# A change to a kernel

A Trainium2 kernel in Tile. Each change is traced through the code before it is run; then its result is given, and at the end why.

## The inputs

From the reference program:

~~~python
D_MODEL = 1024
BATCH = 1
SEQ = 1024
DEPTH = 1
D_MIX = D_MODEL
D_POOL = D_MIX // 2
D_LRU = D_MIX - D_POOL
POOL_WINDOWS = (2, 4, 8, 16)
N_POOL_GROUPS = len(POOL_WINDOWS)
POOL_GROUP_WIDTH = D_POOL // N_POOL_GROUPS
LRU_HEADS = 8
LRU_BLOCK = D_LRU // LRU_HEADS
CONV_WIDTH = 4
LRU_C = 8.0
D_FF = 4 * D_MODEL
PLE_DIM = 256
RMS_EPS = 1e-6
D_IN_PROJ = D_POOL + D_LRU + D_LRU
MIX_WIDTH = D_MODEL
ATTN_WIDTH = MIX_WIDTH // 2
SSM_WIDTH = MIX_WIDTH - ATTN_WIDTH
HEAD_DIM = 64
N_HEADS = ATTN_WIDTH // HEAD_DIM
DILATED_BRANCHES = ((128, 1), (512, 4), (2048, 16))
BLOCK = 128
SSM_GROUP = 16
N_SSM_GROUPS = SSM_WIDTH // SSM_GROUP
STATE_DIM = 64
D_FF_2 = 2816
IN_WIDTH = 3 * ATTN_WIDTH + SSM_WIDTH
NORM_EPS = 1e-6
DT_MIN = 1e-3
DT_MAX = 1e-1
_drawn_inputs = setup_inputs
def setup_inputs(seed=0):
    out = dict(first_inputs(seed))
    for name, value in second_inputs(seed + 1).items():
        if name != "x":
            out[name + "_2"] = value
    return out
def setup_inputs(seed=0):
    import zlib
    import numpy as np
    out = dict(_drawn_inputs(seed))
    spreads = {}
    factors = {'pool_b': 5.984,
     'conv_b': 5.14,
     'gate_a_b': 62.697,
     'gate_x_b': 43.799,
     'norm_ple_g': 8.0,
     'b_ple_gate': 64.0,
     'a_re_2': 200.0,
     'b_glu_2': 25.201,
     'ffn2_post_g_2': 3.535,
     'a_im_2': 35.368,
     'log_dt_2': 42.384,
     'b_re_2': 48.152,
     'b_im_2': 49.736,
     'c_re_2': 48.632,
     'c_im_2': 49.256}
    for name, (base, spread) in spreads.items():
        noise = np.random.default_rng([zlib.crc32(name.encode()), seed]).standard_normal(out[name].shape)
        drawn = base * np.exp(spread * noise) if base else spread * noise
        out[name] = __import__('jax').numpy.asarray(drawn.astype(out[name].dtype))
    for name, factor in factors.items():
        out[name] = (out[name] * factor).astype(out[name].dtype)
    return out
~~~

## The kernel

This version passes the check below. Parts that the changes do not touch are left out, as marked.

~~~python
from contextlib import ExitStack
import numpy as np
import concourse.bass as bass
import concourse.bacc as bacc
import concourse.tile as tile
from concourse import mybir
from concourse.bass_utils import run_bass_kernel_spmd
from concourse.masks import make_identity
F32 = mybir.dt.float32
F32R = mybir.dt.float32r
I32 = mybir.dt.int32
AF = mybir.ActivationFunctionType
ALU = mybir.AluOpType
PSUM = bass.MemoryType.PSUM
DRAM = bass.MemoryType.DRAM
P = 128
S = 1024
D = 1024
NT = S // P
H = 512
EPS = 1e-6
WINDOWS = (2, 4, 8, 16)
NEG = -1.0e30
NW = 5
NF = 22
LN2_HI, LN2_LO = 0.693359375, -2.12194440e-4
MAGIC = 12582912.0
VECS = (("norm_mix_g", 8), ("norm_mlp_g", 8), ("norm_ple_g", 8), ("ffn1_pre_g_2", 8), ("mix_pre_g_2", 8),
        ("ffn2_pre_g_2", 8), ("pool_b", 4), ("pool_scale", 4), ("conv_w", 16), ("conv_b", 4),
        ("gate_a_b", 4), ("gate_x_b", 4), ("lru_L", 4), ("b_glu_2", 4))
COL = {}
for _name, _n in VECS:
    COL[_name] = sum(COL_N for _, COL_N in VECS[: len(COL)])
NVEC = sum(n for _, n in VECS)
def up_pieces(w, starts):
    k = w.shape[0] // P
    return np.stack([w[:, c : c + P].reshape(k, P, P).transpose(1, 0, 2).reshape(P, k * P) for c in starts])
def half_pieces(w, c0):
    return np.stack([w[r : r + 256, c0 : c0 + H].reshape(2, P, H).transpose(1, 0, 2).reshape(P, 2 * H)
                     for r in range(0, w.shape[0], 256)])
def row_pieces(w):
    return w.reshape(-1, P, D)
def layout(a):
# ... lines 44 to 84 left out
    lnc = np.where(cnt > 0, np.log(np.maximum(cnt, 1)), NEG)
    z["bias"] = np.stack([2.0 ** -(h + 1) * dist - lnc for h in range(8)]).astype(np.float32)
    return z
class Z:
    def __init__(self, m, gain, whole):
        self.m, self.gain, self.whole = m, gain, whole
        self.src, self.left = [None] * NT, [0, 1]
        self.tiles = [[], []]
        self.drain = None
    def put(self, t, x, r):
        xs = self.m.u("xs", tag="u" if self.whole or t < 4 else "s")
        self.m.nc.vector.tensor_scalar(out=xs, in0=x, scalar1=r, scalar2=None, op0=ALU.mult)
        self.src[t] = xs
    def __call__(self, m, k, sl):
        if self.whole:
            if len(self.tiles[m]) == k:
                self.tiles[m].append(self.m.u("zf", F32R))
            return self.tiles[m][k][:, sl]
        n = sl.start // H
        if not self.tiles[n]:
            self.tiles[n] = [self.m.u("z", F32R, [P, 2, H]) for _ in range(8)]
        return self.tiles[n][k][:, m, slice(sl.start - n * H, sl.stop - n * H, sl.step)]
    def settle(self):
        if self.drain:
            self.drain()
            self.drain = None
    def ready(self, half):
        if half not in self.left:
            return
        self.left.remove(half)
        nc = self.m.nc
        if half:
            self.settle()
        sl = slice(half * H, half * H + H)
        for k in range(8):
            pp = self.m.bank()
            for t in reversed(range(4 * half, 4 * half + 4)):
                nc.tensor.transpose(pp[:, t % 4 * P : (t % 4 + 1) * P], self.src[t][:, k * P : (k + 1) * P], self.m.idn)
            g = self.m.c(self.gain, k)
# ... lines 124 to 128 left out
class Model:
    def __init__(self, ctx, tc, a, out):
        self.tc, self.nc, self.a, self.out = tc, tc.nc, a, out
        pool = lambda n, b, **k: ctx.enter_context(tc.tile_pool(name=n, bufs=b, **k))
        self.pc = pool("c", 1)
        self.pu = pool("u", 24)
        self.pw = pool("w", NW)
        self.pr = pool("r", 2)
        self.pt = pool("t", 5)
        self.psm = pool("sm", 8)
        self.pd = pool("d", 1, space=DRAM)
        self.ps = pool("ps", 8, space=PSUM)
    def u(self, name, dt=F32, shape=None, tag="u"):
        n = {"u": 24, "x": 8, "s": 4, "g": 1, "dg": 1}[tag]
        return self.pu.tile(shape or [P, D], dt, name=name, tag=tag, bufs=n)
    def tmp(self, name, shape=None, dt=F32):
        return self.pt.tile(shape or [P, H], dt, name=name, tag="t")
    def sm(self, name, n=1):
        return self.psm.tile([P, n], F32, name=name, tag="s%d" % n, bufs=8 if n < 16 else 1)
    def bank(self, name="b"):
        return self.ps.tile([P, H], F32, name=name, tag="b")
    def consts(self):
        nc, a = self.nc, self.a
        self.idn = self.pc.tile([P, P], F32, name="idn")
        make_identity(nc, self.idn)
        self.mh = self.pc.tile([P, 1], F32, name="mh")
        nc.vector.memset(self.mh, -0.5)
        self.eps = self.pc.tile([P, 1], F32, name="eps")
        nc.vector.memset(self.eps, EPS)
        raw = self.tmp("vraw", [NVEC, P])
        nc.sync.dma_start(out=raw, in_=a["vecs"])
        pp = self.bank()
        nc.tensor.transpose(pp[:, :NVEC], raw, self.idn[:NVEC, :NVEC])
        self.cv = self.pc.tile([P, NVEC], F32, name="cv")
        nc.vector.tensor_copy(self.cv, pp[:, :NVEC])
    def c(self, name, k=0):
        j = COL[name] + k
        return self.cv[:, j : j + 1]
    def after(self, ins, first):
        self.tc.add_manual_dep(ins.ins, first.ins.name, mybir.DependencyInfo(
            mybir.DependencyClass.NoSync, mybir.DependencyReason.SCHED_ONLY), reason="after")
    def raw(self, src, shape=None, name="raw", tag="raw"):
        r = self.pr.tile([P] + (shape or [D]), F32, name=name, tag=tag)
        self.nc.sync.dma_start(out=r, in_=src)
        return r
    def plan(self):
        a = self.a
        q = []
        def add(name, which, k=None):
            for j in which:
                q.append((a[name][j], k))
# ... lines 180 to 189 left out
        def ffn(n):
            for j in range(NF // 2):
                if j > 1:
                    add("f%d_out" % n, (2 * j - 4, 2 * j - 3))
                for f in (2 * j, 2 * j + 1):
                    add("f%d_in" % n, (f, NF + f), 8)
            add("f%d_out" % n, range(NF - 4, NF))
# ... lines 197 to 203 left out
        ffn(2)
        self.queue, self.ahead, self.at = q, [], 0
    def fetch(self, src, k):
        nc = self.nc
        n = src.shape[-1]
        r = self.raw(src, [n])
        shape = [P, k, n // k] if k else [P, n]
        h = self.pw.tile(shape, F32R, name="wh", tag="wh")
        l = self.pw.tile(shape, F32R, name="wl", tag="wl")
        if k:
            r = r.rearrange("p (k f) -> p k f", k=k)
        nc.scalar.activation(h, r, AF.Copy)
        nc.gpsimd.tensor_tensor(l, r, h.bitcast(F32), op=ALU.subtract)
        return h, l
    def prefetch(self, n):
        while self.at < len(self.queue) and len(self.ahead) < n:
            self.ahead.append(self.fetch(*self.queue[self.at]))
            self.at += 1
    def take(self, m):
        self.prefetch(m)
        r, self.ahead = self.ahead[:m], self.ahead[m:]
        self.prefetch(NW - m)
        return r
    def squares(self, src):
        ss = self.sm("ss")
        junk = self.tmp("junk", [P, D], mybir.dt.bfloat16)
        self.nc.scalar.activation(junk, src, AF.Square, accum_out=ss)
        return ss
    def root(self, src):
        ss, r = self.squares(src), self.sm("r")
        self.nc.scalar.activation(r, ss, AF.Sqrt, scale=1.0 / D, bias=self.eps)
        return ss, r
    def inv(self, s):
        v = self.nc.vector
        ss, r = s
        n = self.sm("n")
        v.tensor_scalar(out=ss, in0=ss, scalar1=1.0 / D, scalar2=EPS, op0=ALU.mult, op1=ALU.add)
        v.reciprocal(r, r)
        v.scalar_tensor_tensor(out=n, in0=r, scalar=r, in1=ss, op0=ALU.mult, op1=ALU.mult)
        v.tensor_scalar(out=n, in0=n, scalar1=-0.5, scalar2=1.5, op0=ALU.mult, op1=ALU.add)
        v.tensor_tensor(r, r, n, op=ALU.mult)
        return r
    def rstd(self, src):
        nc = self.nc
        ss, v, r = self.squares(src), self.sm("v"), self.sm("r")
        nc.gpsimd.tensor_scalar(out=v, in0=ss, scalar1=1.0 / D, scalar2=EPS, op0=ALU.mult, op1=ALU.add)
        nc.gpsimd.tensor_tensor(r, v, self.mh, op=ALU.pow)
        return r
    def follow(self, gain, *stages, whole=False):
        state = {}
        z = Z(self, gain, whole) if gain else None
        n = len(stages)
        def step(k, t, *args):
            state[t] = stages[k](t, *(args if k == 0 else (state[t],)))
            if k == n - 1 and gain:
                z.put(t, *state[t])
        def done(t, *args):
            step(0, t, *args)
            for k in range(1, n):
                if k <= t < NT - 1:
                    step(k, t - k)
        def drain():
            for t in range(NT - 1, NT - 1 + n):
                for k in range(1, n):
                    if 0 <= t - k < NT:
                        step(k, t - k)
# ... lines 270 to 272 left out
    def ups_first(self, pieces, z, use):
        nc = self.nc
        for n in range(2):
            z.ready(n)
            sl = slice(n * H, n * H + H)
            for i, (wh, wl) in enumerate(pieces):
                pp = self.bank()
                for k in range(8):
                    nc.tensor.matmul(pp, wh[:, k, :], z(0, k, sl), start=k == 0, stop=False)
                    nc.tensor.matmul(pp, wh[:, k, :], z(1, k, sl), start=False, stop=False)
                    nc.tensor.matmul(pp, wl[:, k, :], z(0, k, sl), start=False, stop=k == 7)
                use(i, n, pp)
    def ups(self, pieces, z):
        nc = self.nc
        nk = pieces[0][0].shape[1]
        res = []
        for wh, wl in pieces:
            pp = [self.bank(), self.bank()]
            for k in range(nk):
                for w, m in ((wh, 0), (wh, 1), (wl, 0)):
                    for n in range(2):
                        nc.tensor.matmul(pp[n], w[:, k, :], z(m, k, slice(n * H, n * H + H)),
                                         start=k == 0 and w is wh and m == 0, stop=k == nk - 1 and w is wl)
            res.append(pp)
        return res
    def down(self, hs, ws, X, init=False, done=None):
        nc = self.nc
        nf = len(hs)
        for t in range(NT):
            pp = [self.bank(), self.bank()]
            ts = slice(t * P, (t + 1) * P)
            for f in range(nf):
                hh, hl = hs[f]
                wh, wl = ws[f]
                for w in (wh, wl):
                    for n in range(2):
# ... lines 309 to 313 left out
            for n in range(2):
                sl = slice(n * H, n * H + H)
                if init:
                    nc.scalar.activation(X[t][:, sl], pp[n], AF.Copy)
# ... lines 318 to 340 left out
    def pool_out(self, g, d):
        nc = self.nc
        hi, lo = self.u("yh", F32R), self.u("yl", F32R)
        for n in range(2):
            sl = slice(n * H, n * H + H)
            q = self.bank()
            nc.tensor.matmul(q, self.pw_sb[:, g, :], d[:, sl], start=True, stop=True)
            y = self.tmp("py")
            nc.vector.tensor_scalar(out=y, in0=q, scalar1=self.c("pool_b", g), scalar2=self.c("pool_scale", g),
                                    op0=ALU.add, op1=ALU.mult)
# ... lines 351 to 353 left out
    def lru_u(self, u, n, pp):
        self.nc.scalar.activation(u[:, n * H : n * H + H], pp, AF.Copy)
    def lru_gl(self, gl, n, pp):
        self.nc.scalar.activation(gl[:, n * H : n * H + H], pp, AF.Gelu_apprx_tanh)
    def lru_in(self, j, u, gl):
        nc = self.nc
        xb = self.u("xb", tag="s")
        nc.vector.tensor_scalar(out=xb, in0=u, scalar1=self.c("conv_w", 12 + j), scalar2=self.c("conv_b", j),
                                op0=ALU.mult, op1=ALU.add)
        for sh in (1, 2, 3):
            nc.vector.scalar_tensor_tensor(out=xb[:, sh:], in0=u[:, : S - sh],
                                           scalar=self.c("conv_w", 4 * (3 - sh) + j), in1=xb[:, sh:],
                                           op0=ALU.mult, op1=ALU.add)
        return dict(j=j, xb=xb, gl=gl)
    def lru_gates(self, st):
        nc = self.nc
        for s in st:
            j, xb = s["j"], s["xb"]
            r, i = s["r"], s["i"] = self.u("lr"), self.u("li")
            for n in range(2):
                sl = slice(n * H, n * H + H)
                for wt, bias, o in ((self.bda, "gate_a_b", r), (self.bdx, "gate_x_b", i)):
                    q = self.bank()
                    nc.tensor.matmul(q, wt[:, j, :], xb[:, sl], start=True, stop=True)
                    nc.scalar.activation(o[:, sl], q, AF.Sigmoid, bias=self.c(bias, j))
    def lru_out(self, st):
        nc = self.nc
# ... lines 381 to 399 left out
    def mix_consts(self):
        nc, a = self.nc, self.a
        bd = self.u("bd", shape=[P, 2, 4, P], tag="g")
        nc.sync.dma_start(out=bd, in_=a["gates"].rearrange("p (n j o) -> p n j o", n=2, j=4))
        self.bda, self.bdx = bd[:, 0], bd[:, 1]
        self.pw_sb = self.tmp("pw_sb", [P, 4, P])
        nc.sync.dma_start(out=self.pw_sb, in_=a["pool_w"].rearrange("p (j o) -> p j o", j=4))
        self.cnt = self.pc.tile([P, 16], F32, name="cnt")
        for t in range(15):
            nc.gpsimd.memset(self.cnt[:, t : t + 1], 1.0 / (t + 1))
        L = self.cv[:, COL["lru_L"] : COL["lru_L"] + 4]
        t = [self.pc.tile([P, 4], F32, name="ls%d" % k) for k in range(5)]
# ... lines 412 to 423 left out
        self.c8 = self.pc.tile([P, 4], F32, name="c8")
        self.nc8 = self.pc.tile([P, 4], F32, name="nc8")
        nc.vector.scalar_tensor_tensor(out=self.c8, in0=t[3], scalar=-16.0, in1=t[4], op0=ALU.mult, op1=ALU.add)
        nc.vector.tensor_scalar(out=self.nc8, in0=self.c8, scalar1=-1.0, scalar2=None, op0=ALU.mult)
    def mixer1(self):
        nc, a = self.nc, self.a
        X = [self.u("X", tag="x") for _ in range(NT)]
        for t in range(NT):
            nc.sync.dma_start(out=X[t], in_=a["x"][t * P : (t + 1) * P, :])
            if t == 3:
                self.prefetch(2)
        z = Z(self, "norm_mix_g", False)
        for half in range(2):
            r = [self.rstd(X[half * 4 + q]) for q in range(4)]
            for q in range(4):
                z.put(half * 4 + q, X[half * 4 + q], r[q])
            if half == 0:
                ws = self.take(4)
        y = {}
        st = []
        for jj in range(2):
            if jj == 0:
                lg = []
                def use(i, n, pp):
                    if n == 0:
                        lg.append(self.u("lg"))
                    (self.lru_u if i < 2 else self.lru_gl)(lg[i], n, pp)
                self.ups_first(ws, z, use)
                self.mix_consts()
            else:
                ul = self.ups(self.take(2), z)
                self.lru_gates(st)
                ug = self.ups(self.take(2), z)
                lg = [self.u("lg", tag="x") for _ in range(4)]
                for i, pp in enumerate(ul + ug):
# ... lines 459 to 463 left out
            else:
                y[4], y[5] = self.lru_out(st0)
        u1 = [self.pool_in(2 + f, pp) for f, pp in enumerate(self.ups(self.take(2), z))]
        self.lru_gates(st)
        u0 = [self.pool_in(f, pp) for f, pp in enumerate(self.ups(self.take(2), z))]
        y[6], y[7] = self.lru_out(st)
        X = [self.u("X", tag="x") for _ in range(NT)]
        self.down([y[4], y[5]], self.take(2), X, init=True)
        y[3], y[2] = self.pool_out(3, u1[1]), self.pool_out(2, u1[0])
        y[1], y[0] = self.pool_out(1, u0[1]), self.pool_out(0, u0[0])
        self.down([y[6], y[7]], self.take(2), X)
        def residual(t):
            r = self.raw(a["x"][t * P : (t + 1) * P, :], name="xr", tag="xr")
            nc.vector.tensor_tensor(X[t], X[t], r, op=ALU.add)
            return self.root(X[t])
        done, z = self.follow("norm_mlp_g", residual, lambda t, r: (X[t], self.inv(r)))
        self.down([y[k] for k in (2, 3, 0, 1)], self.take(4), X, done=done)
        return X, z
    def pair(self):
        return self.u("hh", F32R), self.u("hl", F32R)
    def relu2(self, h, n, pp):
        nc = self.nc
        hh, hl = h
        sl = slice(n * H, n * H + H)
        r = self.tmp("r")
        nc.scalar.activation(r, pp, AF.Relu)
        nc.vector.tensor_tensor(r, r, r, op=ALU.mult)
        nc.scalar.activation(hh[:, sl], r, AF.Copy)
        nc.vector.tensor_tensor(hl[:, sl], r, hh.bitcast(F32)[:, sl], op=ALU.subtract)
    def mlp(self, X, z, aside={}):
        hs = []
        def use(i, n, pp):
            if n == 0:
                hs.append(self.pair())
            self.relu2(hs[i], n, pp)
        self.ups_first(self.take(4), z, use)
        for j in range(1, 15):
            self.down(hs[:2], self.take(2), X)
            hs = hs[2:]
            if j in aside:
                aside[j]()
            for pp in self.ups(self.take(2), z):
                hs.append(self.pair())
                for n in range(2):
                    self.relu2(hs[-1], n, pp[n])
        self.ple_in()
        done, z = self.follow("norm_ple_g", lambda t: self.root(X[t]), lambda t, r: (X[t], self.inv(r)))
        self.down(hs, self.take(4), X, done=done)
        return z
    def ple_in(self):
        nc = self.nc
        self.pt_ = []
        for k in range(2):
            hi, lo = self.u("pth", F32R), self.u("ptl", F32R)
            pt = self.raw(self.a["pT"][k * P : (k + 1) * P, :])
            nc.scalar.activation(hi, pt, AF.Copy)
            nc.gpsimd.tensor_tensor(lo, pt, hi.bitcast(F32), op=ALU.subtract)
            self.pt_.append((hi, lo))
    def ple(self, X, z, follow):
# ... lines 523 to 525 left out
        for n in range(2):
            sl = slice(n * H, n * H + H)
            (wh, wl), = self.take(1)
            pj = []
            for t in range(NT):
                ts = slice(t * P, (t + 1) * P)
                pp = self.bank()
                for k, (hi, lo) in enumerate(self.pt_):
# ... lines 534 to 539 left out
                pj.append(pj2[:, t % 2, :])
            ws = self.take(4)
            def gate(t, pp):
                s = self.tmp("sg")
                nc.vector.tensor_tensor(s, pp, gb[:, sl], op=ALU.add)
                nc.scalar.activation(s, s, AF.Sigmoid)
                nc.gpsimd.tensor_tensor(s, s, pj[t], op=ALU.mult)
                return s
            def add(t, s):
                nc.vector.tensor_tensor(X[t][:, sl], X[t][:, sl], s, op=ALU.add)
            tile_at = lambda t: slice(t * P, (t + 1) * P)
            if n == 0:
                s = None
                z.ready(0)
                for t in range(4):
                    pp = self.bank()
                    self.tokmm(pp, z, tile_at(t), ws)
                    s, s0 = gate(t, pp), s
                    if t:
# ... lines 559 to 562 left out
                for m in range(4):
                    for t in range(4):
                        self.tokmm(pp[t], z, tile_at(4 + t), ws, range(2 * m, 2 * m + 2))
                ss = [gate(4 + t, pp[t]) for t in range(4)]
                for t in range(4):
                    add(4 + t, ss[t])
            else:
                done, z2 = follow(gate, add)
                for t in range(NT):
                    pp = self.bank()
                    self.tokmm(pp, z, tile_at(t), ws)
                    done(t, pp)
                return z2
    def tokmm(self, pp, z, ts, ws, ks=range(8)):
        nc = self.nc
        for k in ks:
            wh, wl = ws[k // 2]
            zh, zl = z(0, k, ts), z(1, k, ts)
            nc.tensor.matmul(pp, zh, wh[:, k % 2, :], start=k == 0, stop=False)
            nc.tensor.matmul(pp, zh, wl[:, k % 2, :], start=False, stop=False)
            nc.tensor.matmul(pp, zl, wh[:, k % 2, :], start=False, stop=k == 7)
    def bcast(self, v, name):
        t = self.u(name, tag="g")
        self.nc.sync.dma_start(out=t, in_=v.partition_broadcast(P))
        return t
    def spill(self, name):
        return [self.pd.tile([P, D], F32, name="%s%d" % (name, t), tag="%s%d" % (name, t)) for t in range(NT)]
# ... lines 590 to 593 left out
        def first(t, pp):
            if t == 0:
                gf.append(self.raw(self.a["rows"][1].partition_broadcast(P), name="gfin", tag="xr"))
            return gate(t, pp)
        def second(t, s):
            add(t, s)
            return self.rstd(X[t])
        def third(t, r):
            nc.vector.scalar_tensor_tensor(out=X[t], in0=X[t], scalar=r, in1=gf[0], op0=ALU.mult, op1=ALU.mult)
            r = self.rstd(X[t])
            nc.scalar.dma_start(out=self.xd[t], in_=X[t])
            return r
# ... lines 606 to 608 left out
        def first(t):
            x = self.raw(xin[t], name="xr", tag="xr")
            r = self.root(Y[t])
            nc.gpsimd.tensor_tensor(Y[t], Y[t], G, op=ALU.mult)
            return x, r
        def second(t, s):
            x, r = s
            nc.vector.scalar_tensor_tensor(out=Y[t], in0=Y[t], scalar=self.inv(r), in1=x, op0=ALU.mult, op1=ALU.add)
            r = self.root(Y[t]) if gain else None
            nc.scalar.dma_start(out=xout[t], in_=Y[t])
            return r
# ... lines 620 to 622 left out
    def swiglu(self, h, n, pg, pu):
        nc = self.nc
        hh, hl = h
        sl = slice(n * H, n * H + H)
        s = self.tmp("sw")
        nc.scalar.activation(s, pg, AF.Silu)
        nc.vector.tensor_tensor(s, s, pu, op=ALU.mult)
        nc.scalar.activation(hh[:, sl], s, AF.Copy)
        nc.vector.tensor_tensor(hl[:, sl], s, hh.bitcast(F32)[:, sl], op=ALU.subtract)
    def ffn(self, z, seam):
        nj = NF // 2
        hs, gate = [], [None]
        def use(i, n, pp):
            if i % 2 == 0:
                gate[0] = pp
                if n == 0:
                    hs.append(self.pair())
            else:
                self.swiglu(hs[i // 2], n, gate[0], pp)
        self.ups_first(self.take(4), z, use)
        Y = [self.u("Y", tag="x") for _ in range(NT)]
        for j in range(1, nj):
            if j > 1:
                self.down(hs[:2], self.take(2), Y, init=j == 2)
                hs = hs[2:]
            for f in range(2):
                pg, pu = self.ups(self.take(2), z)
                hs.append(self.pair())
                for n in range(2):
                    self.swiglu(hs[-1], n, pg[n], pu[n])
        done, z = seam(Y)
        self.down(hs, self.take(4), Y, done=done)
        return z
    def half_scale(self, row, name):
        g = self.bcast(self.a["rows"][row], name)
        self.nc.scalar.activation(g, g, AF.Copy, scale=0.5)
        return g
    def exp_acc(self, x, n, nw):
        v = self.nc.vector
        T = lambda k: self.sv[:, n + k * nw : n + (k + 1) * nw]
# ... lines 663 to 681 left out
    def s5_small(self):
# ... lines 683 to 686 left out
        par = self.psm.tile([P, 96], F32, name="s5a", tag="s5a", bufs=1)
        nc.sync.dma_start(out=par, in_=a["s5a"])
        are, aim, ldt = par[:, 0:32], par[:, 32:64], par[:, 64:96]
        small = lambda name, n=32: self.psm.tile([P, n], F32, name=name, tag=name, bufs=1)
# ... lines 691 to 730 left out
        v.memset(pi[:, 0:32], 0.0)
        v.tensor_tensor(pr[:, 32:64], ex[:, 0:32], cs, op=ALU.mult)
        v.tensor_copy(pi[:, 32:64], ni)
        for d in range(1, 8):
            o, q = slice(32 * d + 32, 32 * d + 64), slice(32 * d, 32 * d + 32)
            v.tensor_tensor(t1, pr[:, q], pr[:, 32:64], op=ALU.mult)
            v.tensor_tensor(t2, pi[:, q], pi[:, 32:64], op=ALU.mult)
            v.tensor_tensor(pr[:, o], t1, t2, op=ALU.subtract)
            v.tensor_tensor(t1, pr[:, q], pi[:, 32:64], op=ALU.mult)
            v.tensor_tensor(t2, pi[:, q], pr[:, 32:64], op=ALU.mult)
            v.tensor_tensor(pi[:, o], t1, t2, op=ALU.add)
        fr, fi, den = cm1, cs, sv2[:, 960:992]
        v.tensor_tensor(t1, are, are, op=ALU.mult)
        v.tensor_tensor(t2, aim, aim, op=ALU.mult)
        v.tensor_tensor(den, t1, t2, op=ALU.add)
        v.reciprocal(den, den)
        v.tensor_tensor(t1, nr, are, op=ALU.mult)
        v.tensor_tensor(t2, ni, aim, op=ALU.mult)
        v.tensor_tensor(fr, t1, t2, op=ALU.add)
        v.tensor_tensor(fr, fr, den, op=ALU.mult)
        v.tensor_tensor(t1, ni, are, op=ALU.mult)
        v.tensor_tensor(t2, nr, aim, op=ALU.mult)
        v.tensor_tensor(fi, t1, t2, op=ALU.subtract)
        v.tensor_tensor(fi, fi, den, op=ALU.mult)
        wb, wc = self.raw(a["s5w"][0]), self.raw(a["s5w"][1])
        t1w, t2w, y1, y2 = wb[:, 0:512], wb[:, 512:1024], wc[:, 0:512], wc[:, 512:1024]
        nc.scalar.activation(t2w[0:64], t2w[0:64], AF.Copy, scale=-1.0)
        xb, xc = self.u("sxb", tag="s", shape=[P, 2, 512]), self.u("sxc", tag="s", shape=[P, 2, 512])
        x1, x2 = xb[:, 0, :], xb[:, 1, :]
        g3 = lambda t: t.rearrange("p (g c) -> p g c", c=16)
        bc = lambda t: t.unsqueeze(2).broadcast_to([P, 32, 16])
        tp = self.tmp("s5t")
        v.tensor_tensor(g3(x1), g3(t1w), bc(fr), op=ALU.mult)
        v.tensor_tensor(g3(tp), g3(t2w), bc(fi), op=ALU.mult)
        v.tensor_tensor(x1, x1, tp, op=ALU.add)
        v.tensor_tensor(g3(x2), g3(t2w), bc(fr), op=ALU.mult)
        v.tensor_tensor(g3(tp), g3(t1w), bc(fi), op=ALU.mult)
        v.tensor_tensor(x2, x2, tp, op=ALU.subtract)
        nc.scalar.activation(xc[0:64, 0, :], y1[0:64], AF.Copy)
        nc.scalar.activation(xc[64:128, 0, :], y1[64:128], AF.Copy, scale=-1.0)
        nc.scalar.activation(xc[:, 1, :], y2, AF.Copy, scale=-1.0)
        self.sxy = self.pd.tile([P, 4, 512], F32, name="sxy", tag="sxy")
        nc.sync.dma_start(out=self.sxy[:, 0:2, :], in_=xb)
        nc.sync.dma_start(out=self.sxy[:, 2:4, :], in_=xc)
        self.sd = [self.pd.tile([4, P, D], F32, name="s5_%d" % e, tag="s5_%d" % e) for e in range(8)]
        dsk = self.psm.tile([16, 32], F32, name="dsk", tag="dsk", bufs=1)
        nc.sync.dma_start(out=dsk, in_=a["s5d"])
        self.dsk = dsk
    def s5_eighth(self, e):
        nc = self.nc
        gs = slice(4 * e, 4 * e + 4)
        dr = self.sd[e]
        xy = self.psm.tile([P, 4, 64], F32, name="xy", tag="xy", bufs=1)
        nc.sync.dma_start(out=xy, in_=self.sxy[:, :, 64 * e : 64 * e + 64])
        X1, X2, Y1, Y2 = (xy[:, k, :] for k in range(4))
        over = lambda t: t.rearrange("p (g c) -> p g c", c=16).unsqueeze(2).broadcast_to([P, 4, 8, 16])
        def power(t, d0):
            t = t.rearrange("p (d g) -> p g d", g=32)[:, gs, d0 : d0 + 8]
            return t.unsqueeze(3).broadcast_to([P, 4, 8, 16])
        f4 = lambda t: t.rearrange("p (g d c) -> p g d c", g=4, c=16)
        def combine(t, p0, a, b, op):
            x = self.tmp("s5e")
            nc.vector.tensor_tensor(f4(t), over(a), power(self.pwr, p0), op=ALU.mult)
            nc.gpsimd.tensor_tensor(f4(x), over(b), power(self.pwi, p0), op=ALU.mult)
            nc.vector.tensor_tensor(t, t, x, op=op)
        bt = self.tmp("bt")
        combine(bt, 0, X1, X2, ALU.add)
        b = self.u("s5b", tag="s", shape=[P, 2, H])
        pp = self.bank()
        for k in range(4):
            nc.tensor.transpose(pp[:, k * P : (k + 1) * P], bt[:, k * P : (k + 1) * P], self.idn)
        nc.scalar.activation(b[:, 0, :], pp, AF.Copy)
        s3 = pp.rearrange("p (g s) -> p g s", g=4)
        d3 = b[:, 1, :].rearrange("p (g s) -> p g s", g=4)
        nc.scalar.activation(d3[:, :, 0:64], s3[:, :, 64:128], AF.Copy)
        nc.vector.tensor_scalar(out=d3[:, :, 64:128], in0=s3[:, :, 0:64], scalar1=-1.0, scalar2=None, op0=ALU.mult)
        nc.sync.dma_start(out=dr[0], in_=b.rearrange("p a c -> p (a c)"))
        c = self.u("s5c", tag="s", shape=[P, 2, H])
        combine(c[:, 0, :], 1, Y1, Y2, ALU.add)
        combine(c[:, 1, :], 1, Y2, Y1, ALU.subtract)
        nc.sync.dma_start(out=dr[1], in_=c.rearrange("p a c -> p (a c)"))
        kk = self.tmp("kk", [16, 4, P])
        pp = self.bank()
        for g in range(4):
            x = X1[:, 16 * g : 16 * g + 16]
            nc.tensor.matmul(pp[0:16, g * P : g * P + 16], x, Y1[:, 16 * g : 16 * g + 16], start=True, stop=True)
            nc.tensor.matmul(pp[0:16, g * P + 16 : g * P + P], x, c[:, 0, g * P : g * P + 112], start=True, stop=True)
        nc.scalar.activation(kk, pp[0:16].rearrange("p (g c) -> p g c", g=4), AF.Copy)
        dd = self.sm("dd", 64)
        d3 = dd[0:16].rearrange("p (g c) -> p g c", c=16)
        nc.vector.tensor_tensor(d3, self.idn[0:16, 0:16].unsqueeze(1).broadcast_to([16, 4, 16]),
                                self.dsk[:, gs].unsqueeze(2).broadcast_to([16, 4, 16]), op=ALU.mult)
        nc.vector.tensor_tensor(kk[:, :, 0:16], kk[:, :, 0:16], d3, op=ALU.add)
        m = self.tmp("s5m", [P, 4, P])
        nc.gpsimd.memset(m, 0.0)
        for r in range(8):
            nc.sync.dma_start(out=m[16 * r : 16 * r + 16, :, 16 * (7 - r) : P], in_=kk[:, :, 0 : 16 * (r + 1)])
        nc.sync.dma_start(out=dr[2][:, 0:H], in_=m.rearrange("p g c -> p (g c)"))
        cs = self.u("s5p", tag="s", shape=[P, 2, 4, P])
        co, si = cs[:, 0], cs[:, 1]
        nc.gpsimd.memset(co[:, :, 0:1], 1.0)
        nc.gpsimd.memset(si[:, :, 0:1], 0.0)
        for k in range(7):
            w = 1 << k
            cb = self.bc[:, 32 * k + 4 * e : 32 * k + 4 * e + 4].unsqueeze(2).broadcast_to([P, 4, w])
            sb = self.bs[:, 32 * k + 4 * e : 32 * k + 4 * e + 4].unsqueeze(2).broadcast_to([P, 4, w])
            t = self.tmp("ph", [P, 2, 4, w])
            nc.vector.tensor_tensor(co[:, :, w : 2 * w], co[:, :, 0:w], cb, op=ALU.mult)
            nc.gpsimd.tensor_tensor(t[:, 0], si[:, :, 0:w], sb, op=ALU.mult)
            nc.vector.tensor_tensor(si[:, :, w : 2 * w], si[:, :, 0:w], cb, op=ALU.mult)
            nc.gpsimd.tensor_tensor(t[:, 1], co[:, :, 0:w], sb, op=ALU.mult)
            nc.vector.tensor_tensor(co[:, :, w : 2 * w], co[:, :, w : 2 * w], t[:, 0], op=ALU.subtract)
            nc.vector.tensor_tensor(si[:, :, w : 2 * w], si[:, :, w : 2 * w], t[:, 1], op=ALU.add)
        nc.sync.dma_start(out=dr[3], in_=cs.rearrange("p a g c -> p (a g c)"))
    def s5_u(self, z, ws):
        nc = self.nc
        self.ut = [self.u("ut", shape=[P, 8, 8, 16]) for _ in range(4)]
        for r in range(8):
            pp = self.bank()
            self.tokmm(pp, z, slice(r, S, 8), ws)
            for q in range(4):
                o = self.ut[q][:, :, 7 - r, :]
                i = pp[:, q * P : (q + 1) * P].rearrange("p (g c) -> p g c", c=16)
                if q % 2:
                    nc.vector.tensor_copy(o, i)
                else:
                    nc.scalar.activation(o, i, AF.Copy)
    def s5_main(self, e):
        nc = self.nc
        L = []
        for k in range(4):
            if k == 3:
                t = self.pr.tile([P, 2, H], F32, name="s5l3", tag="xr")
            else:
                t = self.u("s5l%d" % k, tag="dg" if k == 2 else "s", shape=[P, 2, H])
            if k == 2:
                d = nc.sync.dma_start(out=t[:, 0, :], in_=self.sd[e][k][:, 0:H])
            else:
                d = nc.sync.dma_start(out=t.rearrange("p a c -> p (a c)"), in_=self.sd[e][k])
            self.after(d, self.mark)
            L.append(t)
        B, C, MU, T = L
        MU = MU[:, 0:1, :]
        U = self.tmp("s5u")
        ut = self.ut[e // 2].rearrange("p g d c -> p (g d c)")
        pp = self.bank()
        for k in range(4):
            o = (4 * (e % 2) + k) * P
            nc.tensor.transpose(pp[:, k * P : (k + 1) * P], ut[:, o : o + P], self.idn)
        nc.scalar.activation(U, pp, AF.Copy)
        yield
        w = self.u("s5t", shape=[P, 2, H])
        for m in range(2):
            pp = self.bank()
            for k in range(4):
                gp = slice(k * P, (k + 1) * P)
                nc.tensor.matmul(pp[:, gp], B[:, m, gp], U[:, gp], start=True, stop=True)
            nc.vector.tensor_tensor(w[:, m, :], pp, T[:, m, :], op=ALU.mult)
        nc.gpsimd.tensor_tensor(w[:, 0, :], w[:, 0, :], w[:, 1, :], op=ALU.add)
        for k in range(4):
            gp = slice(k * P, (k + 1) * P)
            nc.vector.tensor_tensor_scan(out=w[:, 1, gp], data0=self.r8[:, 4 * e + k : 4 * e + k + 1].to_broadcast([P, P]),
                                         data1=w[:, 0, gp], initial=0.0, op0=ALU.mult, op1=ALU.add)
        G = [t.rearrange("p (g c) -> p g c", g=4) for t in (w[:, 0, :], self.tmp("s5g"))]
        g3 = lambda t: t.rearrange("p (g c) -> p g c", g=4)[:, :, 0 : P - 1]
        for m, eng in ((0, nc.vector), (1, nc.gpsimd)):
            nc.gpsimd.memset(G[m][:, :, 0:1], 0.0)
            eng.tensor_tensor(G[m][:, :, 1:P], g3(T[:, m, :]), g3(w[:, 1, :]), op=ALU.mult)
        Y = yield
        pp = self.bank()
        for k in range(4):
            gp = slice(k * P, (k + 1) * P)
            nc.tensor.matmul(pp[:, gp], U[:, gp], MU[:, 0, gp], start=True, stop=False)
            nc.tensor.matmul(pp[:, gp], G[0][:, k, :], C[:, 0, gp], start=False, stop=False)
            nc.tensor.matmul(pp[:, gp], G[1][:, k, :], C[:, 1, gp], start=False, stop=True)
        for k in range(4):
            nc.scalar.activation(Y[:, :, 4 * (e % 2) + k, :],
                                 pp[:, k * P : (k + 1) * P].rearrange("p (t c) -> p t c", t=8), AF.Gelu_apprx_tanh)
        yield
    def s5_out(self, Y):
        nc = self.nc
        yt = self.u("yt")
        y3 = yt.rearrange("p (c t) -> p t c", t=8)
        for n in range(2):
            pp = self.bank()
            for k in range(4):
                nc.tensor.transpose(pp[:, k * P : (k + 1) * P],
                                    Y[:, 4 * n + k].rearrange("p g c -> p (g c)"), self.idn)
            nc.vector.tensor_copy(y3[:, 4 * n : 4 * n + 4, :], pp.rearrange("p (t c) -> p t c", t=4))
        return yt
    def hilo(self, t, tag="u"):
        hi, lo = self.u("hi", F32R, tag=tag), self.u("lo", F32R, tag=tag)
        self.nc.scalar.activation(hi, t, AF.Copy)
        self.nc.gpsimd.tensor_tensor(lo, t, hi.bitcast(F32), op=ALU.subtract)
        return hi, lo
    def glu(self, ys):
        nc = self.nc
        self.ssm = [self.pd.tile([P, S], F32, name="ssm%d" % k, tag="ssm%d" % k) for k in range(4)]
        y2 = [self.hilo(y) for y in ys]
        z = lambda m, k, sl: y2[k][m][:, sl]
        for j in range(2):
            ups = self.ups(self.take(2), z)
            for f in range(2):
                k = 2 * j + f
                for n in range(2):
                    sl = slice(n * H, n * H + H)
                    s = self.tmp("gs")
                    nc.scalar.activation(s, ups[f][n], AF.Sigmoid, bias=self.c("b_glu_2", k))
                    nc.vector.tensor_tensor(ys[k][:, sl], s, ys[k][:, sl], op=ALU.mult)
                nc.sync.dma_start(out=self.ssm[k], in_=ys[k])
    def qk(self, z, pieces, tag, first=False):
        res = []
        def use(i, n, pp):
            if n == 0:
                res.append(self.u("qk", tag=tag))
            self.mark = self.nc.scalar.activation(res[i][:, n * H : n * H + H], pp, AF.Copy,
                                                  scale=1.0 if i % 2 else -0.125)
        if first:
            self.ups_first(pieces, z, use)
        else:
            for i, pp in enumerate(self.ups(pieces, z)):
                for n in range(2):
                    use(i, n, pp[n])
        return list(zip(res[::2], res[1::2]))
    def v_proj(self, z, ws, t, half):
        if half == 0:
            self.vp = self.bank()
        self.tokmm(self.vp, z, slice(t * P, (t + 1) * P), ws, range(4 * half, 4 * half + 4))
        if half:
            if t % 2 == 0:
                self.V.append(self.u("v", tag="x", shape=[P, 2, 8, 64]))
            self.nc.scalar.activation(self.V[t // 2][:, t % 2], self.vp.rearrange("p (h e) -> p h e", h=8), AF.Copy)
    def heads_in(self, q, k):
        nc = self.nc
        kl = self.u("kl", F32R)
        res = []
        for a in range(2):
            me, other = slice(64 * a, 64 * a + 64), slice(64 - 64 * a, 128 - 64 * a)
            qq, kd = self.u("qq", F32R), self.u("kd", F32R)
            nc.scalar.activation(qq[me], q[me], AF.Copy)
            nc.scalar.activation(kd[me], k[me], AF.Copy)
            nc.gpsimd.tensor_copy(kd[other], kd[me])
            nc.gpsimd.tensor_tensor(qq[other], q[me], qq.bitcast(F32)[me], op=ALU.subtract)
            nc.gpsimd.tensor_tensor(kl[me], k[me], kd.bitcast(F32)[me], op=ALU.subtract)
            res.append((qq, kd, kl[me], me))
        return res
    def softmax(self, ops, bias, half):
        nc = self.nc
        qq, kd, kl, me = ops
        if half:
            ps = [self.u("P") for _ in range(4)]
        else:
            two = [self.u("P", shape=[P, 2, H]) for _ in range(2)]
            ps = [two[c // 2][:, c % 2] for c in range(4)]
        mx, den = self.sm("mx", 8), self.sm("den", 4)
        for c, p in enumerate(ps):
            qb = 4 * half + c
            w = (qb + 1) * P
            o = 896 - qb * P
            cuts = [0, w] if w <= H else ([0, 384, w] if w < 896 else [0, H, w])
            init = 3.0e38
            for n, (k0, k1) in enumerate(zip(cuts, cuts[1:])):
                pp = self.bank()[:, : k1 - k0]
                qs = slice(qb * P, (qb + 1) * P)
                nc.tensor.matmul(pp, qq[:, qs], kd[:, k0:k1], start=True, stop=False)
                nc.tensor.matmul(pp, qq[me, qs], kl[:, k0:k1], start=False, stop=True)
                m = mx[:, c : c + 1] if n == len(cuts) - 2 else mx[:, 4 + c : 5 + c]
                nc.vector.tensor_tensor_reduce(out=p[:, k0:k1], in0=pp, in1=bias[:, o + k0 : o + k1], scale=1.0,
                                               scalar=init, op0=ALU.add, op1=ALU.min, accum_out=m)
                init = m
            nc.scalar.activation(p[:, :w], p[:, :w], AF.Exp, scale=-1.0, bias=mx[:, c : c + 1], accum_out=den[:, c : c + 1])
            nc.vector.reciprocal(den[:, c : c + 1], den[:, c : c + 1])
            nc.vector.tensor_scalar(out=p[:, :w], in0=p[:, :w], scalar1=den[:, c : c + 1], scalar2=None, op0=ALU.mult)
        return ps
    def values(self, h, ps, half, at):
        nc = self.nc
        po = self.bank("po")
        me = slice(64 * (h % 2), 64 * (h % 2) + 64)
        last = 4 * half + 3
        for kt in range(last + 1):
            c0 = max(0, kt - 4 * half)
            sl = slice(c0 * P, H)
            pp = self.bank()
            for c in range(c0, 4):
                nc.tensor.transpose(pp[:, c * P : (c + 1) * P], ps[c][:, kt * P : (kt + 1) * P], self.idn)
            pt = self.tmp("pt")
            if kt % 2:
                nc.vector.tensor_copy(pt[:, sl], pp[:, sl])
            else:
                nc.scalar.activation(pt[:, sl], pp[:, sl], AF.Copy)
            nc.tensor.matmul(po[me, sl], self.V[kt // 2][:, kt % 2, h, :], pt[:, sl], start=kt == 0, stop=kt == last)
        nc.scalar.activation(at[me, half * H : half * H + H], po[me], AF.Copy)
    def attention(self, qk):
        at, late = [], []
        ops = [self.heads_in(*qk[0])]
        for j in range(4):
            at.append(self.u("at"))
            for a in range(2):
                h = 2 * j + a
                bias = self.raw(self.a["bias"][h], name="bias", tag="xr")
                if a == 0 and j < 3:
                    ops.append(self.heads_in(*qk[j + 1]))
                for half in range(2):
                    ps = self.softmax(ops[j][a], bias, half)
                    late.append((h, ps, half, at[j]))
                    if len(late) > 2:
                        self.values(*late.pop(0))
        while late:
            self.values(*late.pop(0))
        return [self.hilo(t) for t in at]
    def mixer2(self, z, seam, dbg=False):
        nc = self.nc
        qk = self.qk(z, self.take(4), "x", first=True)
        self.s5_u(z, self.take(4))
        ys, self.V = [], []
        ws = self.take(4)
        main = [self.s5_main(e) for e in range(8)]
        next(main[0])
        next(main[0])
        next(main[1])
        for e in range(8):
            if e < 7:
                next(main[e + 1])
            self.v_proj(z, ws, e, 0)
            if e % 2 == 0:
                Y = self.u("s5y", shape=[P, 8, 8, 16])
            main[e].send(Y)
            if e < 6:
                next(main[e + 2])
            self.v_proj(z, ws, e, 1)
            if e % 2:
                ys.append(self.s5_out(Y))
        for j in range(2):
            qk += self.qk(z, self.take(2), "s")
        self.glu(ys)
        at = self.attention(qk)
        parts = [self.hilo(self.raw(y, tag="xr")) for y in self.ssm] + at
        if dbg:
            for n, (hi, lo) in enumerate(parts[4:] + parts[:4]):
                t = self.u("dbg")
                nc.vector.tensor_tensor(t, hi.bitcast(F32), lo.bitcast(F32), op=ALU.add)
                nc.sync.dma_start(out=self.out[n * P : (n + 1) * P, :], in_=t)
            return
        Y = [self.u("Y", tag="x") for _ in range(NT)]
        for j in range(2):
            self.down(parts[2 * j : 2 * j + 2], self.take(2), Y, init=j == 0)
        done, z = seam(Y)
        self.down(parts[4:], self.take(4), Y, done=done)
        return z
    def block2(self, z, upto):
        x0, x1, x2 = self.xd, self.spill("xb"), self.spill("xc")
        rows = lambda: [self.out[t * P : (t + 1) * P, :] for t in range(NT)]
        G = self.half_scale(2, "g1")
        last = upto == "f1"
        z = self.ffn(z, lambda Y: self.seam(Y, G, x0, rows() if last else x1, None if last else "mix_pre_g_2", True))
        if last:
            return z()
        if upto == "as":
            return self.mixer2(z, None, True)
        G2 = self.bcast(self.a["rows"][3], "g2")
        last = upto == "mix2"
        z = self.mixer2(z, lambda Y: self.seam(Y, G2, x1, rows() if last else x2, None if last else "ffn2_pre_g_2"))
        if last:
            return z()
        G3 = self.half_scale(4, "g3")
        self.ffn(z, lambda Y: self.seam(Y, G3, x2, rows(), None))()
    def dump(self, X):
        for t in range(NT):
            self.nc.sync.dma_start(out=self.out[t * P : (t + 1) * P, :], in_=X[t])
def build(tc, a, out, upto="all", skip=False):
    with ExitStack() as ctx:
        m = Model(ctx, tc, a, out)
        m.consts()
        m.plan()
        X, z = m.mixer1()
        if upto == "mix1":
            return m.dump(X)
        aside = {e + 3: (lambda e=e: m.s5_eighth(e)) for e in range(8)}
        aside[1] = m.s5_small
        z = m.mlp(X, z, aside)
        if upto == "mlp":
            return m.dump(X)
        m.block2(m.ple(X, z, lambda gate, add: m.enter2(X, gate, add)), upto)
def kernel(**inputs):
    arrays = {"in_" + k: np.ascontiguousarray(v) for k, v in layout(inputs).items()}
    nc = bacc.Bacc("TRN2", target_bir_lowering=False, num_devices=1, dynamic_dma_scratch_size=1024)
    a = {k[3:]: nc.dram_tensor(k, v.shape, F32, kind="ExternalInput").ap() for k, v in arrays.items()}
    out = nc.dram_tensor("out", (1, S, D), F32, kind="ExternalOutput").ap()
    with tile.TileContext(nc, schedule_with_timeline_sim=True) as tc:
        build(tc, a, out[0])
    r = run_bass_kernel_spmd(nc, [arrays], core_ids=[0])
    return r.results[0]["out"]
~~~

## The check

Each version is built for the chip and then run in the instruction-level simulator with its race detector on. The run must end, and the outputs must be finite and agree with the reference within bounds. A version can fail by a data race, a semaphore race, a deadlock, NaN or inf, wrong values, a read of memory that it has not written, or a refusal by the build. The simulator fills memory that was never written with NaN and refuses most reads of bytes that still belong to an earlier tile. Tile gives a tile its slot at its first write; tiles of one tag take their slots in the order in which the code first writes them, while other ready work may be reordered; a deadlock over slots is found when the kernel is built. The race detector takes semaphore waits and drains, with what follows from them, as order. Queue order serves between TensorE's matmuls and transposes, except in the row-tile case below; on another engine it does not order a compute instruction's write after an earlier compute instruction's read, whatever the distance. It also counts as data races, when nothing orders them, two engines on one PSUM bank and 32-partition quadrant, reads included; two matmuls from different row tiles of one tiling mode into one bank and quadrant; and two Pool instructions in which different Q7 cores both read or both write the same 16 partitions, the cores being counted from each operand's start partition. A wait on an engine's compute instruction covers its earlier compute instructions. Most reads of SBUF or PSUM bytes last written under another tensor's name are refused, padding included.

## Change 1, to the kernel above

~~~diff
--- before.py
+++ after.py
@@ -928,16 +928,16 @@
         self.ssm = [self.pd.tile([P, S], F32, name="ssm%d" % k, tag="ssm%d" % k) for k in range(4)]
         y2 = [self.hilo(y) for y in ys]
         z = lambda m, k, sl: y2[k][m][:, sl]
-        for j in range(2):
-            ups = self.ups(self.take(2), z)
-            for f in range(2):
-                k = 2 * j + f
-                for n in range(2):
-                    sl = slice(n * H, n * H + H)
-                    s = self.tmp("gs")
-                    nc.scalar.activation(s, ups[f][n], AF.Sigmoid, bias=self.c("b_glu_2", k))
-                    nc.vector.tensor_tensor(ys[k][:, sl], s, ys[k][:, sl], op=ALU.mult)
-                nc.sync.dma_start(out=self.ssm[k], in_=ys[k])
+        ws = self.take(4)
+        for k in range(4):
+            ups, = self.ups(ws[k : k + 1], z)
+            for n in range(2):
+                sl = slice(n * H, n * H + H)
+                s = self.tmp("gs")
+                nc.scalar.activation(s, ups[n], AF.Sigmoid, bias=self.c("b_glu_2", k))
+                nc.vector.tensor_tensor(ys[k][:, sl], s, ys[k][:, sl], op=ALU.mult)
+            nc.sync.dma_start(out=self.ssm[k], in_=ys[k])
+            yield
     def qk(self, z, pieces, tag, first=False):
         res = []
         def use(i, n, pp):
@@ -1020,7 +1020,7 @@
                 nc.scalar.activation(pt[:, sl], pp[:, sl], AF.Copy)
             nc.tensor.matmul(po[me, sl], self.V[kt // 2][:, kt % 2, h, :], pt[:, sl], start=kt == 0, stop=kt == last)
         nc.scalar.activation(at[me, half * H : half * H + H], po[me], AF.Copy)
-    def attention(self, qk):
+    def attention(self, qk, aside):
         at, late = [], []
         ops = [self.heads_in(*qk[0])]
         for j in range(4):
@@ -1033,6 +1033,8 @@
                 for half in range(2):
                     ps = self.softmax(ops[j][a], bias, half)
                     late.append((h, ps, half, at[j]))
+                    if 2 * h + half >= 1:
+                        next(aside, None)
                     if len(late) > 2:
                         self.values(*late.pop(0))
         while late:
@@ -1062,8 +1064,7 @@
                 ys.append(self.s5_out(Y))
         for j in range(2):
             qk += self.qk(z, self.take(2), "s")
-        self.glu(ys)
-        at = self.attention(qk)
+        at = self.attention(qk, self.glu(ys))
         parts = [self.hilo(self.raw(y, tag="xr")) for y in self.ssm] + at
         if dbg:
             for n, (hi, lo) in enumerate(parts[4:] + parts[:4]):
~~~

### Trace

1. The diff, hunk by hunk.
   - `glu`: it becomes a generator. It calls `self.take(4)` once instead of `take(2)` twice, runs one piece per trip, `ups, = self.ups(ws[k : k + 1], z)`, and yields after each `dma_start(out=self.ssm[k], ...)`. Touched: tags "u" (`hi`, `lo`), "t" (`gs`), "b" (two banks a trip), "wh"/"wl" and the "raw" tiles they are made from, DRAM `ssm`.
   - `attention` signature: it gains `aside`.
   - `attention` body: `if 2 * h + half >= 1: next(aside, None)`, placed after `late.append` and before `values`.
   - `mixer2`: the call `self.glu(ys)` goes, and the generator is passed instead. Its body now starts inside attention.

2. Values and indices of `glu`. For k = 0..3, `ws[k : k + 1]` is a one-element list, so `ups` returns one pair and `ups[n]` is a bank. The old code had k = 2j + f, so piece order and `b_glu_2` column are unchanged. `self.ssm` is set on the first `next`. The generator yields four times and attention offers 15 calls (2h + half from 1 to 15), so all four DMAs are issued before `for y in self.ssm` in `mixer2`. Arithmetic closes with no difference.

3. Weights. `take(4)` fetches up to four pairs and then prefetches `NW - m` = 1, so five "wh" and five "wl" tiles against `bufs` NW = 5. The queue is consumed in the same order (the part of `plan` for it is left out). Attention takes no weights, so this closes.

4. Does the "u" tag still have room? `u` gives 24 slots of `[P, D]`. Before attention, z's last reader is `self.qk(z, self.take(2), "s")`; afterwards z, `ut`, `s5t` and `s5y` can all be released. What stays is `ys`, four `yt` tiles: `hilo` reads them and then `nc.vector.tensor_tensor(ys[k][:, sl], s, ys[k][:, sl], ...)` and the `ssm` DMA. In the old order `glu` took 4 + 8 = 12 and ended ahead of attention's tiles. Now the "u" first writes run in this order:
   - `heads_in(*qk[0])`: `kl`, and `qq`, `kd` twice: 5.
   - at h = 0, `heads_in(*qk[j + 1])` for j = 0: 5 more.
   - `softmax` h = 0, half 0: `two`, 2 tiles.
   - `softmax` h = 0, half 1: 4 tiles `P`.
   - first `next(aside)` at 2h + half = 1: `y2 = [self.hilo(y) for y in ys]`, 8 tiles.
   `at[0]` is created before this, but its first write is the last line of `values`, so it holds no slot yet.

5. Which of these can be released before the eight `hilo` tiles are all placed? The `qq` and `kd` of head 0 have their last reads in the h = 0, half 1 softmax, so those 2 go. `kl` serves head 1 too, and head 1's `qq`, `kd` are unread: 3 stay. The five of `qk[1]` stay. The six P tiles wait for `values`, which has not been called, because `late` has length 2 and the test is `len(late) > 2`. `ys` stays: 4. Held: 4 + 3 + 5 + 6 = 18. Adding 8 gives 26 against 24. Six `hilo` tiles fit, `hi` and `lo` of ys[0], ys[1] and ys[2]; the pair of ys[3] does not.

6. Can some `hilo` tile free itself early? Every trip of `ups` runs `for k in range(nk)` with nk taken from the weight shape; `z` indexes `y2[k][m]`, and `y2` has four entries. `y2`'s four entries have 128 partitions each, so the contraction is over 512 and nk is 4. The first piece thus needs y2[3], which has no slot, and y2[0] is needed again by pieces 1 to 3. None of the six placed tiles can go.

7. Can reordering rescue it, by letting `values` for (h = 0, half 0) run its transposes early and free two P tiles? Its "u" write, `at`, comes only at its end, so the transposes themselves need no "u" slot. They need banks, and "b" has 8, first written in code order. Ahead of that call stand:
   - glu piece 0: 2 banks, opened by the k = 0 matmuls on y2[0] and unable to finish without y2[3].
   - `softmax` h = 1, half 0: qb 0..3 with w = 128..512, one cut each, so 4 banks. Each is read by `tensor_tensor_reduce(out=p[:, k0:k1], ...)`, whose P tile stands behind the `hilo` tiles in the "u" order and has no slot.
   - the second `next(aside)`, which precedes `values` in the loop: glu piece 1, 2 banks.
   That is 2 + 4 + 2 = 8, none releasable. The first bank of `values` would be the ninth.

8. A second block on the same escape lies in tag "t". `s = self.tmp("gs")` of glu piece 0 is first written by the Sigmoid, which waits for the finished bank, and it stands before every `pt` of `values`. `po` takes its matmul from `pt`, so `values` cannot finish even with free banks. The P tiles of half 0 are released only after transposes, the first over kt = 0 and 1 and the second over kt = 0..3, which need banks that are drained into `pt`. The cycle is closed: `hilo` of ys[3] waits for a P tile's release, the release waits for `values`, and `values` waits for banks and "t" slots behind glu, which waits for `hilo` of ys[3].

9. Could head 1's or `qk[1]`'s tiles be released instead? Their readers are `softmax` for h = 1 and onward, whose outputs are P tiles behind the same `hilo` writes. Could `ys` go? Its multiply follows the Sigmoid of step 8. No other holder of a "u" slot remains at that point, so no schedule reaches 24.

10. Remaining places. `ssm` is written through `ys` and read later by `self.raw(y, tag="xr")` as named DRAM tiles, an ordinary tracked dependence. PSUM banks are whole tiles per tag, so no new sharing arises between engines. No operand changes memory or engine: Sigmoid reads PSUM on ScalarE, and `hilo`'s GpSimd subtract reads SBUF only, in keeping with the Trainium skill's PSUM page, which says GpSimd cannot access PSUM.

11. Weighing. Arithmetic, weights and DRAM ordering close. The slot count does not: 26 live "u" tiles are required at the first `next(aside)` against 24 slots, and the release that would make room lies behind the same tiles through banks and "t" slots. This holds on every schedule and comes up while slots are assigned, before any simulation. The forecast is a deadlock found when the kernel is built.

Verdict before the run: it deadlocks (chance of passing: 4 in 100).

### Result

The version deadlocked.

~~~text
DeadlockException: Deadlock detected!
Tile g3_17174 (needed by I-17175, InstDMACopy from kernel.py::586) is waiting for a slot of tag 'g' of pool 'u' (bufs=1); all of that tag's slots are held by g2_13156.
Tile wh_16466 (needed by I-16468, InstActivation from kernel.py::215) is waiting for a slot of tag 'wh' (without tag= or offset=, a tile's tag is its name) of pool 'w' (bufs=5); all of that tag's slots are held by wh_14584, wh_14696, wh_14702, wh_14949, wh_14955.
Tile bias_15451 (needed by I-15452, InstDMACopy from kernel.py::172) is waiting for a slot of tag 'xr' of pool 'r' (bufs=2); all of that tag's slots are held by bias_14992, bias_15231.
Tile raw_16476 (needed by I-16477, InstDMACopy from kernel.py::172) is waiting for a slot of tag 'raw' (without tag= or offset=, a tile's tag is its name) of pool 'r' (bufs=2); all of that tag's slots are held by raw_16464, raw_16470.
Tile hi_14943 (needed by I-14945, InstActivation from kernel.py::923) is waiting for a slot of tag 'u' of pool 'u' (bufs=24); all of that tag's slots are held by P_14845, P_14846, P_14877, P_14878, P_14879, P_14880, hi_14931, hi_14935, hi_14939, kd_14821, kd_14832, kd_14839, kl_14812, kl_14830, lo_14932, lo_14936, lo_14940, qq_14820, qq_14831, qq_14838, yt_14073, yt_14250, yt_14427, yt_14551.
Tile b_15060 (needed by I-15061, InstMatmult from kernel.py::1015) is waiting for a slot of tag 'b' (without tag= or offset=, a tile's tag is its name) of pool 'ps' (bufs=8); all of that tag's slots are held by b_14959, b_14960, b_14998, b_15005, b_15012, b_15019, b_15026, b_15027.
If the tiles on a line above must be live at the same time, raise bufs= for their tag or give some of them another tag.
  line 1120, in kernel: with tile.TileContext(nc, schedule_with_timeline_sim=True) as tc:
~~~

## Trying a fix

Steps 4 to 8 found this: `hi_14943` is the seventh `hilo` tile, and the 24 'u' holders are step 5's 18 plus six, with `b_15060` as step 7's ninth bank. The repair must supply slots: four 'x' slots freed by `heads_in`, and a start one half earlier.

~~~diff
--- before.py
+++ after.py
@@ -927,5 +927,5 @@
         nc = self.nc
         self.ssm = [self.pd.tile([P, S], F32, name="ssm%d" % k, tag="ssm%d" % k) for k in range(4)]
-        y2 = [self.hilo(y) for y in ys]
+        y2 = [self.hilo(y, "x" if k < 2 else "u") for k, y in enumerate(ys)]
         z = lambda m, k, sl: y2[k][m][:, sl]
         ws = self.take(4)
@@ -1034,6 +1034,5 @@
                     ps = self.softmax(ops[j][a], bias, half)
                     late.append((h, ps, half, at[j]))
-                    if 2 * h + half >= 1:
-                        next(aside, None)
+                    next(aside, None)
                     if len(late) > 2:
                         self.values(*late.pop(0))
~~~

At the first `next` the 'u' count is 4 `yt`, 10 head tiles, 2 P and 4 `hilo`: 20. The next softmax makes at most 24; as pieces release `ys`, the softmax of h = 1, half 1 reaches 24 again, then the last piece frees the rest. In 'x', V holds four slots and the spent `qk` pairs give four. The margin is nil, so a tile that lives longer than counted, or a bank order not foreseen, is the risk. Chance of passing: 84 in 100.

The patched version passed the check.

The run confirms that the two hunks together remove the deadlock; neither was tested alone, and the patched version was not run on a chip. The patch cures the fault for the check: `glu` still runs inside `attention`, one piece per half. It gives up the start at `2 * h + half >= 1`, and `y2[0]` and `y2[1]` now share tag "x".

## Why change 1 failed

The rule that decides the case is in the check's text: tiles of one tag are first written in code order, so a tile must find its slot without a release that itself waits for that tile, be it through the order or the slots of another tag. Before the change, `glu` was called before `attention`, so its `hilo` tiles stood ahead of every attention tile and their release waited for none of them.

On a chip. The build stops while the instructions are being ordered, so no program exists and nothing reaches a chip.

The trace in hindsight. The forecast was right, by the true cause. Steps 4 to 7 decided it, by the slot count and the bank count, and the result settles both. The "t" order of step 8 is not in the message, though the code supports it. Steps 3 and 6 leaned on left-out lines, of `plan` and of the weight layout: in step 6, `nk` of 4 was inferred from `y2` having four entries of 128 partitions. The patched version bears out the slot count at that starting point.

To carry over. When a block is moved into a loop as a generator, count, at each of its steps, the live tiles of each tag it writes, in first-write order, and check whether the releases it needs stand behind its own tiles, through PSUM banks as well as slots.
